# A change to a kernel

A Trainium2 kernel in Tile for eight cores. Each change is traced through the code before it is run; then its result is given, and at the end why.

## The inputs

From the reference program:

~~~python
D_MODEL = 1024
BATCH = 1
SEQ = 512
DEPTH = 1
NSA_HEADS = 8
NSA_KV_HEADS = 2
HEAD_DIM = 64
NSA_WIDTH = NSA_HEADS * HEAD_DIM
KV_WIDTH = NSA_KV_HEADS * HEAD_DIM
POOL_WIDTH = D_MODEL - NSA_WIDTH
POOL_GROUPS = 4
POOL_GROUP_DIM = POOL_WIDTH // POOL_GROUPS
POOL_WINDOWS = (2, 4, 8, 16)
N_GATES = 3 * NSA_HEADS
IN_WIDTH = NSA_WIDTH + 6 * KV_WIDTH + N_GATES + POOL_WIDTH
CMP_BLOCK = 32
CMP_STRIDE = 16
CMP_HIDDEN = 256
SLC_BLOCK = 64
SLC_COUNT = 16
WINDOW = 512
Q_BLOCK = 128
NEG = -1e30
FORCE = 1e6
N_BUCKETS = 32
MAX_DISTANCE = 128
PEER_HEADS = 8
PEER_KEYS = 128
PEER_EXPERTS = PEER_KEYS * PEER_KEYS
PEER_QDIM = 256
PEER_TOPK = 16
TOKEN_CHUNK = 128
ALPHA = (2 * DEPTH) ** 0.25
BETA = (8 * DEPTH) ** -0.25
LN_EPS = 1e-5
kernel_name = "nsa_pool_peer_hybrid_deepnorm"
_drawn_inputs = setup_float32
def setup_float32(seed: int = 0) -> dict:
    key = jax.random.key(0)
    ks = jax.random.split(key, 24)
    nrm = jax.random.normal
    L, D = DEPTH, D_MODEL
    f = CMP_BLOCK * HEAD_DIM
    return {
        "x": nrm(ks[0], (BATCH, SEQ, D), jnp.float32),
        "w_in": nrm(ks[1], (L, D, IN_WIDTH), jnp.float32) * D ** -0.5,
        "rel_table": nrm(ks[2], (N_BUCKETS, NSA_HEADS), jnp.float32) * 0.5,
        "cmp_pe_k": nrm(ks[3], (L, CMP_BLOCK, HEAD_DIM), jnp.float32) * 0.1,
        "cmp_pe_v": nrm(ks[4], (L, CMP_BLOCK, HEAD_DIM), jnp.float32) * 0.1,
        "cmp_k_w1": nrm(ks[5], (L, f, CMP_HIDDEN), jnp.float32) * f ** -0.5,
        "cmp_k_w2": nrm(ks[6], (L, CMP_HIDDEN, HEAD_DIM), jnp.float32) * CMP_HIDDEN ** -0.5,
        "cmp_v_w1": nrm(ks[7], (L, f, CMP_HIDDEN), jnp.float32) * f ** -0.5,
        "cmp_v_w2": nrm(ks[8], (L, CMP_HIDDEN, HEAD_DIM), jnp.float32) * CMP_HIDDEN ** -0.5,
        "pool_w": nrm(ks[9], (L, POOL_GROUPS, POOL_GROUP_DIM, POOL_GROUP_DIM), jnp.float32) * POOL_GROUP_DIM ** -0.5,
        "pool_scale": 1.0 + 0.02 * nrm(ks[10], (L, POOL_WIDTH), jnp.float32),
        "w_out": nrm(ks[11], (L, D, D), jnp.float32) * (D ** -0.5) * BETA,
        "ln1_g": 1.0 + 0.02 * nrm(ks[12], (L, D), jnp.float32),
        "ln1_b": 0.02 * nrm(ks[13], (L, D), jnp.float32),
        "peer_wq": nrm(ks[14], (L, D, PEER_HEADS * PEER_QDIM), jnp.float32) * D ** -0.5,
        "peer_subkeys": nrm(ks[15], (L, 2, PEER_KEYS, PEER_QDIM // 2), jnp.float32) * (PEER_QDIM // 2) ** -0.5,
        "peer_u": nrm(ks[16], (L, PEER_EXPERTS, D), jnp.float32) * D ** -0.5,
        "peer_v": nrm(ks[17], (L, PEER_EXPERTS, D), jnp.float32) * BETA,
        "ln2_g": 1.0 + 0.02 * nrm(ks[18], (L, D), jnp.float32),
        "ln2_b": 0.02 * nrm(ks[19], (L, D), jnp.float32),
    }
def setup_float32(seed=0):
    import zlib
    import numpy as np
    out = dict(_drawn_inputs(seed))
    spreads = {}
    factors = {'cmp_pe_k': 16.272, 'pool_scale': 2.671, 'ln2_g': 8.469, 'ln2_b': 8.28}
    for name, (base, spread) in spreads.items():
        noise = np.random.default_rng([zlib.crc32(name.encode()), seed]).standard_normal(out[name].shape)
        drawn = base * np.exp(spread * noise) if base else spread * noise
        out[name] = __import__('jax').numpy.asarray(drawn.astype(out[name].dtype))
    for name, factor in factors.items():
        out[name] = (out[name] * factor).astype(out[name].dtype)
    return out
def setup_inputs():
    return {k: jnp.asarray(v).astype(jnp.bfloat16) for k, v in setup_float32(0).items()}
~~~

## The kernel

This version passes the check below. Parts that the changes do not touch are left out, as marked.

~~~python
import math
import numpy as np
import ml_dtypes
from concourse import mybir
import concourse.bass as bass
AF = mybir.ActivationFunctionType
ALU = mybir.AluOpType
AX = mybir.AxisListType
BF = mybir.dt.bfloat16
F32 = mybir.dt.float32
F16 = mybir.dt.float16
I32 = mybir.dt.int32
PE, ACT, DVE, POOL, SP = mybir.EngineType.PE, mybir.EngineType.Activation, mybir.EngineType.DVE, mybir.EngineType.Pool, mybir.EngineType.SP
GROUPS = [list(range(8))]
CORES = ("core_a", "core_b", "hbm")
QUAD = ("core_b", "hbm")
ALPHA = 2.0 ** 0.25
EPS = 1e-5
WINDOWS = (2, 4, 8, 16)
RECTS = ((0, 1, 16), (1, 1, 8), (2, 2, 5), (4, 4, 3), (8, 8, 1))
NCAND = sum(na * nb for _, na, nb in RECTS)
def input_shard_spec():
    return {
        "rel_table": (None, CORES),
        "cmp_k_w1": (None, None, QUAD),
        "cmp_v_w1": (None, None, QUAD),
        "cmp_k_w2": (None, QUAD, None),
        "cmp_v_w2": (None, QUAD, None),
        "pool_scale": (None, CORES),
        "peer_wq": (None, None, CORES),
        "peer_u": (None, CORES, None),
        "peer_v": (None, CORES, None),
    }
def _bias_onehot():
    m = np.arange(1024)
    d = 511 - m
    dd = np.maximum(d, 0)
    large = 16 + (np.log(np.maximum(dd, 1).astype(np.float32) / np.float32(16)) / np.float32(math.log(8.0)) * np.float32(16)).astype(np.int32)
    bucket = np.where(dd < 16, dd, np.minimum(large, 31))
    oh = np.zeros((33, 1024), np.float32)
    for j in range(1024):
        oh[bucket[j] if d[j] >= 0 else 32, j] = 1.0
    return oh.astype(ml_dtypes.bfloat16)
def _pool_band():
    out = np.zeros((4, 128, 3, 128), np.float32)
    for w, win in enumerate(WINDOWS):
        s = np.arange(128)[:, None]
        t = np.arange(128)[None, :]
        inside = (s <= t) & (s > t - win)
        out[w, :, 0, :] = inside / np.minimum(t + 1, win) - (s == t)
        out[w, :, 1, :] = inside / win - (s == t)
        out[w, :, 2, :] = ((s - 128) > t - win) / win
    return out.astype(np.float16)
def kernel(tc, ins, outs):
# ... lines 55 to 58 left out
    sums_ = np.tile(np.eye(32, dtype=np.float32), (4, 4))
# ... lines 60 to 72 left out
    def after(inst, dep):
        tc.add_manual_dep(inst.ins, dep.ins.name, mybir.DependencyInfo(mybir.DependencyClass.Sync, mybir.DependencyReason.DATA), reason="order")
    with tc.sbuf_pool(name="w", bufs=1) as wp, tc.sbuf_pool(name="t", bufs=2) as tp, tc.psum_pool(name="ps", bufs=1) as pp:
        def bank(tag, bufs, shape=(128, 512), dt=F32):
            return pp.tile(list(shape), dt, name=f"ps_{tag}", tag=tag, bufs=bufs)
        tab = wp.tile([33, 1], BF, name="tab")
        dve.memset(tab[:], -1e30)
        oh = wp.tile([33, 1024], BF, name="oh", tag="oh")
        act.dma_start(out=oh[:], in_=coh[:, :])
        act.dma_start(out=tab[0:32, :], in_=ins["rel_table"][:, :])
        pe_n = wp.tile([32, 128], BF, name="pe_n")
        act.dma_start(out=pe_n[:, 0:64], in_=ins["cmp_pe_k"][0])
        act.dma_start(out=pe_n[:, 64:128], in_=ins["cmp_pe_v"][0])
        xT = wp.tile([128, 8, 512], BF, name="xT", tag="xT")
        sp.dma_start_transpose(out=xT[:], in_=x[:, :])
        early = wp.tile([128, 8192], BF, name="early", tag="uT1")
# ... lines 89 to 91 left out
        aid = act.partition_id()
        def wload(eng, dst, src, n):
            eng.dma_start(out=w[:, :, dst:dst + n], in_=wv[:, :, src])
        wload(act, 256, bass.ds(512 + (aid // 4) * 64, 64), 64)
# ... lines 96 to 105 left out
        w2 = wp.tile([128, 64], BF, name="w2")
        wz = wp.tile([128, 512], BF, name="wz")
        dve.memset(wz[:], 0.0)
        id16 = wp.tile([128, 128], F16, name="id16")
# ... lines 110 to 112 left out
        jrev = wp.tile([128, 128], BF, name="jrev")
        pool.dma_start(out=jrev[:], in_=cJ[:, :])
        kvg = wp.tile([128, 8], F32, name="kvg")
        pool.dma_start(out=kvg[:], in_=ckvg[bass.ds(gid // 4, 1), :].to_broadcast([128, 8]))
        gsel = wp.tile([128, 8], F32, name="gsel")
        pool.dma_start(out=gsel[:], in_=csel[bass.ds(gid, 1), :].to_broadcast([128, 8]))
        band = wp.tile([128, 3, 128], F16, name="band")
        pool.dma_start(out=band[:], in_=cband[bass.ds(gpg, 1), :, :, :].rearrange("o p a c -> p (o a) c"))
        poolw = wp.tile([128, 64], BF, name="poolw")
        pool.dma_start(out=poolw[:], in_=ins["pool_w"][0][bass.ds(gpg, 1), :, bass.ds((gid % 2) * 64, 64)].rearrange("o c d -> c (o d)"))
        psc = wp.tile([128, 1], BF, name="psc")
        pool.dma_start(out=psc[64:128, :], in_=ins["pool_scale"][:, :].rearrange("o d -> d o"))
        sums = wp.tile([128, 128], F32, name="sums")
        pool.dma_start(out=sums[:], in_=csums[:, :])
        qmask = wp.tile([128, 4], F32, name="qmask")
        pool.dma_start(out=qmask[:], in_=cqm[:, :])
        def warm(n, src):
            pw_ = bank("D", 1)
            for _ in range(n):
                pe.matmul(pw_[:], src[:, 0:128], src[:, 0:512], start=True, stop=True)
        grow = wp.tile([1, 1024], BF, name="grow")
        hank = wp.tile([128, 896], BF, name="hank")
        kcv = wp.tile([128, 544], F16, name="kcv")
        qT = wp.tile([128, 512], F16, name="qT")
        kT = wp.tile([128, 512], F16, name="kT")
        vz = wp.tile([128, 4, 256], F16, name="vz")
        gate = wp.tile([128, 4, 3], F32, name="gate")
        cat = [wp.tile([128, 256], F16, name=f"cat{th}") for th in range(2)]
        psf = wp.tile([128, 1], F32, name="psf")
        idb = wp.tile([128, 128], BF, name="idb")
        hid = wp.tile([128, 31], F16, name="hid")
        hb = wp.tile([128, 1], F32, name="hb")
        cmine = wp.tile([128, 32], F16, name="cmine")
        call = wp.tile([128, 8, 32], F16, name="call")
        lsum = wp.tile([128, 4, 3], F32, name="lsum")
        kcT = wp.tile([128, 31], F16, name="kcT")
        vcm = wp.tile([31, 64], F16, name="vcm")
        pcT = wp.tile([31, 4, 128], F16, name="pcT")
        spare = wp.tile([128, 1], F32, name="spare")
        dve.memset(cmine[:], 0.0)
        def project(ps, col, steps):
            for a in steps:
                pe.matmul(ps[:], w[:, a, col:col + 128], xT[:, a, :], start=a == 0, stop=a == 7)
        def compress_hidden():
            ph = bank("C", 2, (128, 33))
            for pos in range(32):
                for kv in range(2):
                    sl = slice(64 * kv, 64 * kv + 64)
                    pe.matmul(ph[sl, :], w1[sl, pos, :], kcv[sl, pos:pos + 513:16], start=pos == 0, stop=pos == 31)
            dve.tensor_copy(hb[:], ph[:, 32:33])
            act.activation(hid[:], ph[:, 0:31], AF.Gelu, bias=hb[:])
            act.activation(spare[:], wz[:, 0:1], AF.Exp)
        def compress_out():
            pk = bank("C", 2, (128, 31))
            for kv in range(2):
                sl = slice(64 * kv, 64 * kv + 64)
                pe.matmul(pk[sl, :], w2[sl, :], hid[sl, :], start=True, stop=True)
            done = dve.tensor_copy(cmine[:, 0:31], pk[:])
            with tc.collective(replica_groups=GROUPS, shared_outs=[call[:]], sems=1) as cc:
                cc.remote_dma_broadcast_einops(call[:], cmine[:], remote_sem=cc.sems[0], repeat="R p f -> S p R f")
                cc.wait_inc(cc.sems[0], 16, acquire=[call[:]])
            return done
        def values(i):
            ps = bank("A", 3)
            for a in range(8):
                pe.matmul(ps[:, 0:280], xT[:, a, 128 * i:128 * i + 128], w[:, a, 384:664], start=a == 0, stop=a == 7)
            (dve.tensor_copy if i < 2 else act.copy)(vz[:, i, :], ps[:, 0:256])
            act.copy(gts[i // 2][:, i % 2, :], ps[:, 256:280])
        def gates(th, gts):
            gm = tp.tile([128, 6, 8], F32, name="gm")
            dve.tensor_tensor(gm[:], gts[:].rearrange("p i (c h) -> p (i c) h", h=8), gsel[:].unsqueeze(1).to_broadcast([128, 6, 8]), op=ALU.mult)
            g = gate[:, 2 * th:2 * th + 2, :]
            dve.tensor_reduce(g.rearrange("p i c -> p (i c)"), gm[:], axis=AX.X, op=ALU.add)
            act.activation(g, g, AF.Exp, scale=-1.0)
            dve.tensor_scalar(g, g, 1.0, None, op0=ALU.add)
            dve.reciprocal(g, g)
        def pool_window(th):
            pz = bank("B", 2, (128, 256))
            for n in range(2):
                i = 2 * th + n
                o = pz[:, 128 * n:128 * n + 128]
                pe.matmul(o, vz[:, i, 128:256], band[:, 0 if i == 0 else 1, :], start=True, stop=i == 0)
                if i:
                    pe.matmul(o, vz[:, i - 1, 128:256], band[:, 2, :], start=False, stop=True)
            yT = tp.tile([128, 256], F16, name="yT")
            (act.copy if th else dve.tensor_copy)(yT[:], pz[:])
            return yT
        def pool_out(th, yT):
            pq = bank("B", 2, (128, 256))
            pe.matmul(pq[64:128, :], poolw[:], yT[:], start=True, stop=True)
            act.activation(cat[th][64:128, :], pq[64:128, :], AF.Copy, scale=psf[64:128, :])
        def compressed_kv():
            cw = wp.tile([128, 8, 32], F16, name="cw")
            dve.tensor_tensor(cw[:], call[:], kvg[:].unsqueeze(2).to_broadcast([128, 8, 32]), op=ALU.mult)
            cs_ = wp.tile([128, 31], F32, name="cs_")
            dve.tensor_reduce(cs_[:], cw[:, :, 0:31].rearrange("p r n -> p n r"), axis=AX.X, op=ALU.add)
            dve.tensor_copy(kcT[:], cs_[:])
        def compressed_scores():
            pc = bank("A", 3, (128, 4, 31))
            for i in range(4):
                pe.matmul(pc[:, i, :], qT[0:64, 128 * i:128 * i + 128], kcT[0:64, :], start=True, stop=False)
                j0 = 415 - 128 * i
                pe.matmul(pc[:, i, :], jrev[:], hank[:, j0:j0 + 481:16], start=False, stop=True)
            mc = wp.tile([128, 4], F32, name="mc")
            dve.tensor_reduce(mc[:], pc[:], axis=AX.X, op=ALU.max)
            dve.tensor_scalar(mc[:], mc[:], -1e20, None, op0=ALU.max)
            sc = wp.tile([128, 4, 31], F32, name="sc")
            dve.tensor_tensor(sc[:], pc[:], mc[:].unsqueeze(2).to_broadcast([128, 4, 31]), op=ALU.subtract)
            pcm = wp.tile([128, 4, 31], F16, name="pcm")
            act.activation(pcm[:], sc[:], AF.Exp)
            pvt = bank("B", 2, (31, 128), F16)
            pe.transpose(pvt[:], kcT[:], id16[:])
            dve.tensor_copy(vcm[:], pvt[:, 64:128])
            dve.tensor_reduce(lsum[:, :, 0], pcm[:], axis=AX.X, op=ALU.add)
            dve.tensor_scalar(lsum[:, :, 0], lsum[:, :, 0], 1e-30, None, op0=ALU.max)
            return pcm
        def compressed_probs(pcm):
            pct = bank("B", 2, (31, 4, 128), F16)
            for i in range(4):
                pe.transpose(pct[:, i, :], pcm[:, i, :], id16[:])
            dve.tensor_copy(pcT[:], pct[:])
        UNITS = ((1, 0), (1, 1), (0, 0), (0, 1), (3, 0), (3, 1), (2, 0), (2, 1))
        probs, probsT, heads, joined = {}, {}, {}, {}
        def dots(k):
            i, a = UNITS[k]
            n = 128 * (i + 1)
            sl = slice(64 * a, 64 * a + 64)
            ps = bank("A", 3)
            pe.matmul(ps[:, 0:n], qT[sl, 128 * i:128 * i + 128], kT[sl, 0:n], start=True, stop=False)
            pe.matmul(ps[:, 0:n], jrev[:], hank[:, 384 - 128 * i:512], start=False, stop=True)
            return ps
        def score(k, ps=None):
            i, a = UNITS[k]
            n = 128 * (i + 1)
            ps = ps or dots(k)
            nm = tp.tile([128, 1], F32, name="nm", bufs=4)
            dve.tensor_reduce(nm[:], ps[:, 0:n], axis=AX.X, op=ALU.max, negate=True)
            probs[k] = tp.tile([128, 512], F16, name="p", bufs=3)
            act.activation(probs[k][:, 0:n], ps[:, 0:n], AF.Exp, bias=nm[:], accum_out=lsum[:, i, 1 + a:2 + a])
        def turn(k):
            i, a = UNITS[k]
            pt = bank("B", 2, (128, 4, 128), F16)
            for kb in range(i + 1):
                pe.transpose(pt[:, kb, :], probs[k][:, 128 * kb:128 * kb + 128], id16[:])
            probsT[k] = tp.tile([128, 4, 128], F16, name="pT", bufs=3)
            if k % 2:
                dve.tensor_copy(probsT[k][:, 0:i + 1, :], pt[:, 0:i + 1, :])
            else:
                act.copy(probsT[k][:, 0:i + 1, :], pt[:, 0:i + 1, :])
        def weigh_values(k):
            i, a = UNITS[k]
            if k % 4 == 0:
                heads[i // 2] = bank("C", 2, (128, 2, 3, 64))
            for kb in range(i + 1):
                pe.matmul(heads[i // 2][:, i % 2, 1 + a, :], probsT[k][:, kb, :], vz[:, kb, 64 * a:64 * a + 64], start=kb == 0, stop=kb == i)
        def compressed_out(th):
            for n in range(2):
                pe.matmul(heads[th][:, n, 0, :], pcT[:, 2 * th + n, :], vcm[:], start=True, stop=True)
        def join(th):
            cf = tp.tile([128, 2, 3], F32, name="cf")
            dve.reciprocal(cf[:], lsum[:, 2 * th:2 * th + 2, :])
            dve.tensor_tensor(cf[:], cf[:], gate[:, 2 * th:2 * th + 2, :], op=ALU.mult)
            o1 = tp.tile([128, 2, 3, 64], F32, name="o1")
            dve.tensor_tensor(o1[:], heads[th][:], cf[:].unsqueeze(3).to_broadcast([128, 2, 3, 64]), op=ALU.mult)
            o2 = tp.tile([128, 2, 64], F32, name="o2")
            dve.tensor_tensor(o2[:], o1[:, :, 0, :], o1[:, :, 1, :], op=ALU.add)
            o3 = tp.tile([128, 2, 64], F16, name="o3")
            dve.tensor_tensor(o3[:], o2[:], o1[:, :, 2, :], op=ALU.add)
            return o3
        def nsa_out(th, o3):
            pn = bank("D", 1, (64, 256), F16)
            for n in range(2):
                pe.transpose(pn[:, 128 * n:128 * n + 128], o3[:, n, :], id16[:])
            act.copy(cat[th][0:64, :], pn[:])
        wo = wp.tile([128, 8, 1024], BF, name="wo", tag="wo")
        xq = wp.tile([128, 2, 256], BF, name="xq")
        gln = wp.tile([128, 4, 256], BF, name="gln")
        wq = wp.tile([128, 8, 256], BF, name="wq")
        skT = wp.tile([128, 2, 128], BF, name="skT")
        skn = wp.tile([128, 2, 128], BF, name="skn")
        uT = [wp.tile([128, 2, 8, 512], BF, name="uT0"), None]
        def load_u(a):
            if a == 2:
                uT[1] = wp.tile([128, 2, 8, 512], BF, name="uT1", tag="uT1")
            return sp.dma_start_transpose(out=uT[a // 2][:, a % 2], in_=ins["peer_u"][0][a * 512:(a + 1) * 512, :])
        def late_loads(dep):
            wov = ins["w_out"][0].rearrange("(h r p) d -> p h r d", h=2, p=64)
            def wo_part(c, hf):
                after(sp.dma_start(out=wo[64 * hf:64 * hf + 64, 4 * c:4 * c + 4, :], in_=wov[:, hf, 4 * c:4 * c + 4, :]), dep)
# ... lines 302 to 306 left out
            for th in range(2):
                after(pool.dma_start(out=xq[:, th, :], in_=x[bass.ds(256 * th + gid * 32, 32), :].rearrange("t (q c) -> q t c", q=4)), dep)
            for n, k in enumerate(("ln1_g", "ln1_b", "ln2_g", "ln2_b")):
                row = ins[k][:, :]
                after(pool.dma_start(out=gln[:, n, :], in_=bass.AP(row.tensor, row.offset, [[256, 4], [0, 32], [1, 256]])), dep)
            after(pool.dma_start(out=skn[:], in_=ins["peer_subkeys"][0].rearrange("h k d -> k h d")), dep)
        def subkeys():
            psk_ = bank("B", 2, (128, 2, 128), BF)
            for hf in range(2):
                pe.transpose(psk_[:, hf, :], skn[:, hf, :], idb[:])
            act.copy(skT[:], psk_[:])
        def router_loads():
            sp.dma_start(out=wq[:], in_=ins["peer_wq"][0].rearrange("(a p) c -> p a c", p=128))
        def to_tokens(th):
            crc = wp.tile([128, 8, 32], F16, name=f"crc{th}")
            with tc.collective(replica_groups=GROUPS, shared_outs=[crc[:]], sems=1) as cc:
                cc.remote_dma_broadcast_einops(crc[:], cat[th][:].rearrange("p (s f) -> p s f", s=8), remote_sem=cc.sems[0], rearrange="R p S f -> S p R f")
                cc.wait_inc(cc.sems[0], 16, acquire=[crc[:]])
            return crc
        def spread(st, tag):
            se = wp.tile([128, 4, 6], F32, name=f"se{tag}")
            dve.tensor_tensor(se[:], st[:].unsqueeze(1).to_broadcast([128, 4, 6]), qmask[:].unsqueeze(2).to_broadcast([128, 4, 6]), op=ALU.mult)
            return se
        def rstd_of(se, tag):
            pst = bank("C", 2, (128, 24))
            pe.matmul(pst[:], sums[:], se[:].rearrange("p q n -> p (q n)"), start=True, stop=True)
            mv = wp.tile([128, 2], F32, name=f"mv{tag}")
            dve.bn_aggr(mv[:], pst[:])
            rstd = wp.tile([128, 1], F32, name=f"rstd{tag}")
            dve.tensor_scalar(mv[:, 1:2], mv[:, 1:2], EPS, None, op0=ALU.add)
            pool.tensor_tensor(rstd[:], mv[:, 1:2], mhalf[:], op=ALU.pow)
            return mv[:, 0:1], rstd[:]
        hT = [None, None]
        hall = [None, None]
        def mix(th, crc):
            pm = bank("A", 3, (128, 256))
            for r in range(8):
                for q in range(4):
                    pe.matmul(pm[32 * q:32 * q + 32, :], crc[:, r, :], wo[:, r, 256 * q:256 * q + 256], start=r == 0, stop=r == 7, tile_position=(0, 32 * q))
            rr = wp.tile([128, 256], F32, name=f"rr{th}")
            dve.scalar_tensor_tensor(rr[:], xq[:, th, :], ALPHA, pm[:], op0=ALU.mult, op1=ALU.add)
            st1 = wp.tile([128, 6], F32, name=f"st1{th}")
            dve.bn_stats(st1[:], rr[:])
            se = spread(st1, f"a{th}")
            yield
            mu, rstd = rstd_of(se, f"a{th}")
            dve.scalar_tensor_tensor(rr[:], rr[:], mu, gln[:, 0, :], op0=ALU.subtract, op1=ALU.mult)
            yield
            nrm = wp.tile([128, 256], F16, name=f"nrm{th}")
            dve.scalar_tensor_tensor(nrm[:], rr[:], rstd, gln[:, 1, :], op0=ALU.mult, op1=ALU.add)
            yield
            ptr = bank("B", 2, (128, 2, 128), F16)
            for c in range(2):
                pe.transpose(ptr[:, c, :], nrm[:, 128 * c:128 * c + 128], id16[:])
            hT[th] = wp.tile([128, 8, 32], F16, name=f"hT{th}")
            dve.tensor_copy(hT[th][:].rearrange("p (q c) t -> p c q t", c=2), ptr[:].rearrange("p c (q t) -> p c q t", t=32))
        def share_h(th):
            hall[th] = wp.tile([128, 8, 256], F16, name=f"hall{th}", tag=("xT", "hall1")[th])
            with tc.collective(replica_groups=GROUPS, shared_outs=[hall[th][:]], sems=1) as cc:
                cc.remote_dma_broadcast_einops(hall[th][:], hT[th][:].rearrange("p a t -> p (a t)"), remote_sem=cc.sems[0], repeat="R p f -> S p R f")
                cc.wait_inc(cc.sems[0], 16, acquire=[hall[th][:]])
            hall[th] = hall[th][:].rearrange("p r (a t) -> p a r t", t=32)
        def query(th):
            qh = wp.tile([128, 2, 256], F16, name=f"qh{th}")
            for half in range(2):
                ps = bank("A", 3, (128, 256))
                for a in range(8):
                    pe.matmul(ps[:], wq[:, a, 128 * half:128 * half + 128], hall[th][:, a, :, :], start=a == 0, stop=a == 7)
                dst, src = qh[:, half, :].rearrange("p (g s a) -> p s g a", g=2, a=16), ps[:].rearrange("p (s g a) -> p s g a", g=2, a=16)
                if th or half:
                    act.copy(dst, src)
                else:
                    dve.tensor_copy(dst, src)
                yield qh
        mhalf = wp.tile([128, 1], F32, name="mhalf")
        pool.memset(mhalf[:], -0.5)
        gts = [wp.tile([128, 2, 24], F32, name=f"gts{th}") for th in range(2)]
        with tc.manual_schedule(engines={PE, ACT, DVE, POOL, SP}):
            for j in range(2):
                pg = bank("A", 3)
                pe.matmul(pg[0:1, :], tab[:], oh[:, 512 * j:512 * j + 512], start=True, stop=True)
                dve.tensor_copy(grow[:, 512 * j:512 * j + 512], pg[0:1, :])
            g0 = grow[0:1, 0:896]
            act.dma_start(out=hank[:], in_=bass.AP(g0.tensor, g0.offset, [list(g0.ap[0]), [1, 128], [1, 896]]))
            dve.tensor_copy(idb[:], id16[:])
            act.activation(spare[:], wz[:, 0:1], AF.Gelu)
            warm(4, wz)
            ps = bank("A", 3)
            project(ps, 256, range(8))
            ppe = bank("B", 2, (128, 32), BF)
            pe.transpose(ppe[:], pe_n[:], idb[0:32, 0:32])
            dve.tensor_copy(kcv[:, 0:512], ps[:])
            dve.tensor_copy(kcv[:, 512:544], ppe[:])
            ps = bank("A", 3)
            for a in range(8):
                for hf in range(2):
                    pe.matmul(ps[64 * hf:64 * hf + 64, :], w[:, a, 0:64], xT[:, a, :], start=a == 0, stop=a == 7)
            qdone = act.mul(qT[:], ps[:], 0.125)
            compress_hidden()
# ... lines 406 to 442 left out
            stage = mix(0, crc0)
            next(stage)
            values(3)
            turn(4)
            next(stage)
            gates(1, gts[1])
            score(6)
# ... lines 450 to 452 left out
            ps = dots(7)
            next(stage)
            warm(2, wz)
            turn(6)
            score(7, ps)
            next(stage, None)
            share_h(0)
            weigh_values(5)
# ... lines 461 to 469 left out
            q0 = query(0)
            next(q0)
            qh = next(q0)
        crc1 = to_tokens(1)
        load_u(2)
        load_u(3)
        TP = 16
        iot = wp.tile([128, 128, TP], F16, name="iot")
        pool.iota(iot[:], [[1, 128], [0, TP]], base=0, channel_multiplier=0, allow_small_or_imprecise_dtypes=True)
        iok = wp.tile([128, 4, 128], I32, name="iok")
        pool.iota(iok[:], [[0, 4], [1, 128]], base=0, channel_multiplier=0)
        ioc = wp.tile([128, 2, NCAND], I32, name="ioc")
        off = 0
        for a0, na, nb in RECTS:
            pool.iota(ioc[:, :, off:off + na * nb], [[0, 2], [16, na], [1, nb]], base=16 * a0, channel_multiplier=0)
            off += na * nb
        io16 = wp.tile([128, 2, 16, 32], F16, name="io16")
        pool.iota(io16[:], [[0, 2], [1, 16], [0, 32]], base=0, channel_multiplier=0, allow_small_or_imprecise_dtypes=True)
        v = [wp.tile([128, 8, 1024], BF, name=f"v{c}", tag=("v0", "wo")[c]) for c in range(2)]
        vv = ins["peer_v"][0].rearrange("(a p) d -> p a d", p=128)
        A = [wp.tile([128, 16, 256], BF, name=f"A{th}") for th in range(2)]
        lT = [None, None]
        lrc = [None, None]
        def gelu_pair(th, ep):
            ps = bank("A", 3, (128, 2, 256))
            for k in range(2):
                e = 2 * ep + k
                for a in range(8):
                    mm = pe.matmul(ps[:, k, :], uT[e // 8][:, e // 4 % 2, a, 128 * (e % 4):128 * (e % 4) + 128], hall[th][:, a, :, :], start=a == 0, stop=a == 7)
                if k == 0:
                    yield mm
            act.activation(A[th][:, 2 * ep:2 * ep + 2, :], ps[:], AF.Gelu)
            yield mm
        def scores(th, qh):
            ps = bank("B", 2, (128, 4, 128))
            for half in range(2):
                for g in range(2):
                    pe.matmul(ps[:, 2 * half + g, :], qh[:, half, 128 * g:128 * g + 128], skT[:, half, :], start=True, stop=True)
            return ps
        def route(th, ps):
            top = wp.tile([128, 2, 2, 16], F32, name=f"top{th}")
            spk = tp.tile([128, 4, 128], F32, name="spk", bufs=1)
            dve.scalar_tensor_tensor(spk[:].bitcast(I32), ps[:].bitcast(I32), -128, iok[:], op0=ALU.bitwise_and, op1=ALU.bitwise_or)
            yield
            for half in range(2):
                for g in range(2):
                    dve.max(top[:, half, g, 0:8], spk[:, 2 * half + g, :])
                    tmp = tp.tile([128, 128], F32, name="tmpm", bufs=4)
# ... lines 518 to 520 left out
            idi = tp.tile([128, 2, 32], I32, name="idi")
            dve.tensor_scalar(idi[:], top[:].rearrange("p a h k -> p a (h k)").bitcast(I32), 127, None, op0=ALU.bitwise_and)
            cand = tp.tile([128, 2, NCAND], F32, name="cand", bufs=1)
            off = 0
            for a0, na, nb in RECTS:
                dve.tensor_tensor(
                    cand[:, :, off:off + na * nb].rearrange("p h (a b) -> p h a b", b=nb),
                    top[:, 0, :, a0:a0 + na].unsqueeze(3).to_broadcast([128, 2, na, nb]),
                    top[:, 1, :, 0:nb].unsqueeze(2).to_broadcast([128, 2, na, nb]), op=ALU.add)
                off += na * nb
            cpk = tp.tile([128, 2, NCAND], F32, name="cpk", bufs=1)
            dve.scalar_tensor_tensor(cpk[:].bitcast(I32), cand[:].bitcast(I32), -256, ioc[:], op0=ALU.bitwise_and, op1=ALU.bitwise_or)
            best = tp.tile([128, 2, 16], F32, name="best")
            for g in range(2):
                dve.max(best[:, g, 0:8], cpk[:, g, :])
                tmp = tp.tile([128, NCAND], F32, name="tmpc", bufs=2)
# ... lines 537 to 539 left out
            lst = wp.tile([128, 2, 3, 16], F16, name=f"lst{th}")
            ge = tp.tile([128, 2, 16], F32, name="ge")
            dve.tensor_tensor(ge[:], best[:], best[:, :, 0:1].to_broadcast([128, 2, 16]), op=ALU.subtract)
            act.activation(ge[:], ge[:], AF.Tanh, scale=0.5)
            rki = tp.tile([128, 2, 32], I32, name="rki")
            bb = best[:].rearrange("p h k -> p (h k)").bitcast(I32)
            dve.tensor_scalar(rki[:, 0, :], bb, 255, 4, op0=ALU.bitwise_and, op1=ALU.logical_shift_right)
            dve.tensor_scalar(rki[:, 1, :], bb, 15, None, op0=ALU.bitwise_and)
            rkf = tp.tile([128, 2, 32], F16, name="rkf")
            dve.tensor_copy(rkf[:], rki[:])
            eq = tp.tile([128, 2, 16, 32], F16, name="eq", bufs=1)
            dve.tensor_tensor(eq[:], io16[:], rkf[:].unsqueeze(2).to_broadcast([128, 2, 16, 32]), op=ALU.is_equal)
            for l in range(2):
                el = eq[:, l].rearrange("p a (h k) -> p a h k", h=2)
                dve.tensor_tensor(el, el, idi[:, l, :].rearrange("p (h a) -> p a h", h=2).unsqueeze(3).to_broadcast([128, 16, 2, 16]), op=ALU.mult)
            for n in (8, 4, 2):
                dve.tensor_tensor(eq[:, :, 0:n, :], eq[:, :, 0:n, :], eq[:, :, n:2 * n, :], op=ALU.add)
            dve.tensor_tensor(lst[:, :, 0:2, :].rearrange("p h l k -> p l h k"), eq[:, :, 0, :].rearrange("p l (h k) -> p l h k", h=2), eq[:, :, 1, :].rearrange("p l (h k) -> p l h k", h=2), op=ALU.add)
            gx = tp.tile([128, 2, 16], F32, name="gx")
            dve.tensor_scalar(gx[:], ge[:], -1.0, 1.0, op0=ALU.mult, op1=ALU.add)
            dve.reciprocal(gx[:], gx[:])
            dve.scalar_tensor_tensor(gx[:], ge[:], 1.0, gx[:], op0=ALU.add, op1=ALU.mult)
            gs = tp.tile([128, 2], F32, name="gs")
            dve.tensor_reduce(gs[:], gx[:], axis=AX.X, op=ALU.add)
            dve.reciprocal(gs[:], gs[:])
            dve.tensor_tensor(lst[:, :, 2, :], gx[:], gs[:].unsqueeze(2).to_broadcast([128, 2, 16]), op=ALU.mult)
            lrc[th] = wp.tile([32, 3, 8, 16], F16, name=f"lrc{th}")
            with tc.collective(replica_groups=GROUPS, shared_outs=[lrc[th][:]], sems=1) as cc:
                for l in range(3):
                    cc.remote_dma_broadcast_einops(lrc[th][:, l], lst[:, :, l, :], remote_sem=cc.sems[0], rearrange="R (S a) g k -> S (g a) R k")
                cc.wait_inc(cc.sems[0], 48, acquire=[lrc[th][:]])
        def lists(th):
            plt = bank("C", 2, (128, 3, 32), F16)
            for l in range(3):
                pe.transpose(plt[:, l, :], lrc[th][:, l].rearrange("p r k -> p (r k)"), id16[0:32, 0:32])
            lT[th] = wp.tile([128, 3, 32], F16, name=f"lT{th}")
            dve.tensor_copy(lT[th][:], plt[:])
# ... lines 577 to 579 left out
        def masks_of(th, j):
            ts = slice(TP * j, TP * j + TP)
            def bc(l):
                return lT[th][:, l, ts].unsqueeze(1).to_broadcast([128, 128, TP])
            oab = wp.tile([128, 2, 128, TP], F16, name="oab", tag=f"oab{j}")
            oa, ob = oab[:, 0, :, :], oab[:, 1, :, :]
            first = dve.tensor_tensor(oa, iot[:], bc(0), op=ALU.is_equal)
            if weighed:
                after(first, weighed[-1])
            dve.tensor_tensor(ob, iot[:], bc(1), op=ALU.is_equal)
            weighed.append(dve.tensor_tensor(oa, oa, bc(2), op=ALU.mult))
            masks[th, j] = oa, ob
        def gates_of(th, j):
            oa, ob = masks[th, j]
            ws = tp.tile([128, 128, TP], BF, name="ws", bufs=2)
            for g in range(TP // 4):
                pw = bank("BC"[g % 2], 2, (128, 4, 128))
                for t in range(4):
                    pe.matmul(pw[:, t, :], ob[:, :, 4 * g + t], oa[:, :, 4 * g + t], start=True, stop=True)
                act.copy(ws[:, :, 4 * g:4 * g + 4].rearrange("p i t -> p t i"), pw[:])
            wr = wp.tile([128, 8, 16, TP], BF, name=f"wr{th}{j}", tag=f"wr{j}")
            with tc.collective(replica_groups=GROUPS, shared_outs=[wr[:]], sems=1) as cc:
                cc.remote_dma_broadcast_einops(wr[:].rearrange("p r i t -> p r (i t)"), ws[:].rearrange("p (s i) t -> p s (i t)", s=8), remote_sem=cc.sems[0], rearrange="R p S f -> S p R f")
                cc.wait_inc(cc.sems[0], 16, acquire=[wr[:]])
            wrs[th, j] = wr
        def weigh(th, j, e):
            av = A[th][:, e, :].rearrange("p (r j t) -> p r j t", r=8, t=TP)[:, :, j, :]
            dve.tensor_tensor(av, av, wrs[th, j][:, :, e, :], op=ALU.mult)
        with tc.manual_schedule(engines={PE, DVE, POOL}):
            r0 = route(0, scores(0, qh))
            stage = mix(1, crc1)
            tile0 = gelu_pair(0, 0)
            next(stage)
            next(r0)
            next(tile0)
            next(stage)
            next(r0)
            next(r0)
            next(stage)
            next(tile0)
            next(r0)
            next(stage, None)
            share_h(1)
        for _ in r0:
            pass
        STEPS = (
            (0, 1), (0, 2), (0, 3), "Q1", (1, 0), "L0", "M00", "S1", (1, 1), (1, 2), "W00", (1, 3), (0, 4), "T1",
            (0, 5), "M01", (0, 6), (0, 7), "L1", "M10", (1, 4), "W01", "V00", "V01", (1, 5), "W10", "M11", (1, 6), (1, 7))
        n = 1
        with tc.manual_schedule(engines={PE, ACT, DVE}):
            for step in STEPS:
                if step == "Q1":
                    qh, _ = query(1)
                elif step == "S1":
                    r1 = route(1, scores(1, qh))
                    for _ in range(6):
                        next(r1)
                elif step == "T1":
                    for _ in r1:
                        pass
                elif step[0] == "V":
                    for e in range(16):
                        weigh(int(step[1]), int(step[2]), e)
                elif step[0] == "L":
                    lists(int(step[1]))
                elif step[0] == "M":
                    masks_of(int(step[1]), int(step[2]))
                elif step[0] == "W":
                    gates_of(int(step[1]), int(step[2]))
                else:
                    _, mm = gelu_pair(*step)
                    if 3 <= n < 11:
                        c = n - 3
                        after(sp.dma_start(out=v[c // 4][:, 2 * (c % 4):2 * (c % 4) + 2, :], in_=vv[:, 2 * c:2 * c + 2, :]), mm)
                    n += 1
        ov = outs[0][0].rearrange("(h r t) (q c) -> h q t r c", h=2, t=32, q=4)
        def expert_out(th, q, cs):
            nc_ = len(cs)
            ps = bank("A", 3, (128, 2, 256))
            for k, c in enumerate(cs):
                dt_ = 2 * q + c
                for e in range(16):
                    pe.matmul(ps[:, k, :], v[e // 8][:, e % 8, 128 * dt_:128 * dt_ + 128], A[th][:, e, :], start=e == 0, stop=e == 15)
            so = tp.tile([128, 8, 2, 32], F16, name="so", bufs=2)
            act.copy(so[:, :, 0:nc_, :].rearrange("p s k t -> p k s t"), ps[:, 0:nc_, :].rearrange("p k (s t) -> p k s t", s=8))
            ro = wp.tile([128, 8, nc_, 32], F16, name=f"ro{th}{q}{cs[0]}")
            with tc.collective(replica_groups=GROUPS, shared_outs=[ro[:]], sems=1) as cc:
                cc.remote_dma_broadcast_einops(ro[:].rearrange("p r k t -> p r (k t)"), so[:, :, 0:nc_, :].rearrange("p s k t -> p s (k t)"), remote_sem=cc.sems[0], rearrange="R p S f -> S p R f")
                cc.wait_inc(cc.sems[0], 16, acquire=[ro[:]])
            return th, q, cs, ro
        def combine(part, py, last=False):
            th, q, cs, ro = part
            nc_ = len(cs)
            ht = hT[th][:, 2 * q + cs[0]:2 * q + cs[0] + nc_, :]
            tpos = (0, 32 * q)
            if last:
                ya = wp.tile([128, 32], F16, name="ya")
                dve.tensor_scalar(ya[:], ht[:, 0, :], ALPHA, None, op0=ALU.mult)
                o = py[32 * q:32 * q + 32, 128 * cs[0]:128 * cs[0] + 128]
                pe.matmul(o, ya[:], id16[:], start=True, stop=False, tile_position=tpos)
                for r in range(8):
                    pe.matmul(o, ro[:, r, 0, :], id16[:], start=False, stop=r == 7, tile_position=tpos)
                return
            rs = tp.tile([128, nc_, 32], F32, name=f"rs{nc_}")
            dve.tensor_reduce(rs[:], ro[:].rearrange("p r k t -> p k t r"), axis=AX.X, op=ALU.add)
            yc = tp.tile([128, nc_, 32], F16, name=f"yc{nc_}")
            dve.scalar_tensor_tensor(yc[:], ht, ALPHA, rs[:], op0=ALU.mult, op1=ALU.add)
            for k, c in enumerate(cs):
                pe.matmul(py[32 * q:32 * q + 32, 128 * c:128 * c + 128], yc[:, k, :], id16[:], start=True, stop=True, tile_position=tpos)
        def finish(th, py):
            st2 = wp.tile([128, 6], F32, name=f"st2{th}")
            dve.bn_stats(st2[:], py[:])
            se = spread(st2, f"b{th}")
            yield
            mu, rstd = rstd_of(se, f"b{th}")
            yy = wp.tile([128, 256], F32, name=f"yy{th}")
            dve.scalar_tensor_tensor(yy[:], py[:], mu, gln[:, 2, :], op0=ALU.subtract, op1=ALU.mult)
            yo = wp.tile([128, 256], BF, name=f"yo{th}")
            dve.scalar_tensor_tensor(yo[:], yy[:], rstd, gln[:, 3, :], op0=ALU.mult, op1=ALU.add)
            every = wp.tile([128, 8, 256], BF, name=f"every{th}", tag=("xT", "oab0")[th])
            with tc.collective(replica_groups=GROUPS, shared_outs=[every[:]], sems=1) as cc:
                cc.remote_dma_broadcast_einops(every[:], yo[:], remote_sem=cc.sems[0], repeat="R p f -> S p R f")
                cc.wait_inc(cc.sems[0], 16, acquire=[every[:]])
            for q in range(4):
                eng = sp if q % 2 == 0 else act
                eng.dma_start(out=ov[th, q], in_=every[32 * q:32 * q + 32, :, :])
        parts = [(0, q, (0, 1)) for q in range(4)] + [(1, q, (0, 1)) for q in range(3)] + [(1, 3, (0,)), (1, 3, (1,))]
        py = bank("D", 1, (128, 256))
        done = []
        with tc.manual_schedule(engines={PE}):
            for n, part in enumerate(parts):
                done.append(expert_out(*part))
                if n == 0:
                    gates_of(1, 1)
                    for j in range(2):
                        for e in range(16):
                            weigh(1, j, e)
                if 1 <= n <= 4:
                    combine(done[n - 1], py)
                if n == 4:
                    last = finish(0, py)
                    next(last)
                elif n == 5:
                    next(last, None)
                    py = bank("D", 1, (128, 256))
                elif n == 6:
                    combine(done[4], py)
                    combine(done[5], py)
                elif n == 8:
                    combine(done[6], py)
            combine(done[7], py)
            combine(done[8], py, last=True)
            for _ in finish(1, py):
                pass
~~~

## The check

Each version is built for the chip and then run in the instruction-level simulator with its race detector on. The run must end, and the outputs must be finite and agree with the reference within bounds. A version can fail by a data race, a semaphore race, a deadlock, NaN or inf, wrong values, a read of memory that it has not written, or a refusal by the build. The simulator fills memory that was never written with NaN and refuses most reads of bytes that still belong to an earlier tile. Tile gives a tile its slot at its first write; tiles of one tag take their slots in the order in which the code first writes them, while other ready work may be reordered; a deadlock over slots is found when the kernel is built. The race detector takes semaphore waits and drains, with what follows from them, as order. Queue order serves between TensorE's matmuls and transposes, except in the row-tile case below; on another engine it does not order a compute instruction's write after an earlier compute instruction's read, whatever the distance. It also counts as data races, when nothing orders them, two engines on one PSUM bank and 32-partition quadrant, reads included; two matmuls from different row tiles of one tiling mode into one bank and quadrant; and two Pool instructions in which different Q7 cores both read or both write the same 16 partitions, the cores being counted from each operand's start partition. A wait on an engine's compute instruction covers its earlier compute instructions. Most reads of SBUF or PSUM bytes last written under another tensor's name are refused, padding included.

## Change 1, to the kernel above

~~~diff
--- before.py
+++ after.py
@@ -623,8 +623,8 @@
         for _ in r0:
             pass
         STEPS = (
-            (0, 1), (0, 2), (0, 3), "Q1", (1, 0), "L0", "M00", "S1", (1, 1), (1, 2), "W00", (1, 3), (0, 4), "T1",
-            (0, 5), "M01", (0, 6), (0, 7), "L1", "M10", (1, 4), "W01", "V00", "V01", (1, 5), "W10", "M11", (1, 6), (1, 7))
+            (0, 1), (0, 2), (0, 3), "Q1", (1, 0), "L0", "M01", "S1", (1, 1), (1, 2), "W01", (1, 3), (0, 4), "T1",
+            (0, 5), "M00", (0, 6), (0, 7), "L1", "M11", (1, 4), "W00", "V01", "V00", (1, 5), "W11", "M10", (1, 6), (1, 7))
         n = 1
         with tc.manual_schedule(engines={PE, ACT, DVE}):
             for step in STEPS:
@@ -652,82 +652,123 @@
                         c = n - 3
                         after(sp.dma_start(out=v[c // 4][:, 2 * (c % 4):2 * (c % 4) + 2, :], in_=vv[:, 2 * c:2 * c + 2, :]), mm)
                     n += 1
-        ov = outs[0][0].rearrange("(h r t) (q c) -> h q t r c", h=2, t=32, q=4)
-        def expert_out(th, q, cs):
-            nc_ = len(cs)
-            ps = bank("A", 3, (128, 2, 256))
+        ov = outs[0][0].rearrange("(h r j t) (q c) -> h j q t r c", h=2, j=2, t=16, q=4)
+        GRP = ((0, slice(0, 32)), (1, slice(16, 32)), (1, slice(0, 16)))
+        def expert_out(g, q, cs, mid=None):
+            th, ts = GRP[g]
+            nc_, nt = len(cs), ts.stop - ts.start
+            ps = bank("A", 3, (128, 2, 8 * nt))
             for k, c in enumerate(cs):
                 dt_ = 2 * q + c
                 for e in range(16):
-                    pe.matmul(ps[:, k, :], v[e // 8][:, e % 8, 128 * dt_:128 * dt_ + 128], A[th][:, e, :], start=e == 0, stop=e == 15)
-            so = tp.tile([128, 8, 2, 32], F16, name="so", bufs=2)
+                    av = A[th][:, e, :].rearrange("p (r t) -> p r t", t=32)[:, :, ts]
+                    pe.matmul(ps[:, k, :], v[e // 8][:, e % 8, 128 * dt_:128 * dt_ + 128], av, start=e == 0, stop=e == 15)
+                if mid and k == 0:
+                    mid()
+            so = tp.tile([128, 8, 2, nt], F16, name=f"so{nt}", bufs=2)
             act.copy(so[:, :, 0:nc_, :].rearrange("p s k t -> p k s t"), ps[:, 0:nc_, :].rearrange("p k (s t) -> p k s t", s=8))
-            ro = wp.tile([128, 8, nc_, 32], F16, name=f"ro{th}{q}{cs[0]}")
+            ro = wp.tile([128, 8, nc_, nt], F16, name=f"ro{g}{q}{cs[0]}", tag=f"ro{(g % 2)}{q}{cs[0]}")
             with tc.collective(replica_groups=GROUPS, shared_outs=[ro[:]], sems=1) as cc:
                 cc.remote_dma_broadcast_einops(ro[:].rearrange("p r k t -> p r (k t)"), so[:, :, 0:nc_, :].rearrange("p s k t -> p s (k t)"), remote_sem=cc.sems[0], rearrange="R p S f -> S p R f")
                 cc.wait_inc(cc.sems[0], 16, acquire=[ro[:]])
-            return th, q, cs, ro
-        def combine(part, py, last=False):
-            th, q, cs, ro = part
-            nc_ = len(cs)
-            ht = hT[th][:, 2 * q + cs[0]:2 * q + cs[0] + nc_, :]
+            return g, q, cs, ro
+        def reduce(part):
+            g, q, cs, ro = part
+            th, ts = GRP[g]
+            nc_, nt = len(cs), ts.stop - ts.start
+            rs = tp.tile([128, nc_, nt], F32, name=f"rs{nc_}{nt}")
+            dve.tensor_reduce(rs[:], ro[:].rearrange("p r k t -> p k t r"), axis=AX.X, op=ALU.add)
+            if g == 1:
+                yc = yz[q]
+                dst = yc[:, :, ts]
+            else:
+                yc = tp.tile([128, nc_, nt], F16, name=f"yc{nc_}{nt}")
+                dst = yc[:]
+            dve.scalar_tensor_tensor(dst, hT[th][:, 2 * q + cs[0]:2 * q + cs[0] + nc_, ts], ALPHA, rs[:], op0=ALU.mult, op1=ALU.add)
+            return yc
+        def combine(part, py):
+            g, q, cs, ro = part
+            yc = reduce(part)
+            nt = yc.shape[-1]
+            for k, c in enumerate(cs):
+                pe.matmul(py[32 * q:32 * q + nt, 128 * c:128 * c + 128], yc[:, k, :], id16[:], start=True, stop=True, tile_position=(0, 32 * q))
+        def combine_last(part, py):
+            g, q, cs, ro = part
+            th, ts = GRP[g]
+            ya = wp.tile([128, 32], F16, name="ya")
+            dve.tensor_scalar(ya[:], hT[th][:, 2 * q + cs[0], :], ALPHA, None, op0=ALU.mult)
+            cc = slice(128 * cs[0], 128 * cs[0] + 128)
+            o = py[32 * q:32 * q + 16, cc]
             tpos = (0, 32 * q)
-            if last:
-                ya = wp.tile([128, 32], F16, name="ya")
-                dve.tensor_scalar(ya[:], ht[:, 0, :], ALPHA, None, op0=ALU.mult)
-                o = py[32 * q:32 * q + 32, 128 * cs[0]:128 * cs[0] + 128]
-                pe.matmul(o, ya[:], id16[:], start=True, stop=False, tile_position=tpos)
-                for r in range(8):
-                    pe.matmul(o, ro[:, r, 0, :], id16[:], start=False, stop=r == 7, tile_position=tpos)
-                return
-            rs = tp.tile([128, nc_, 32], F32, name=f"rs{nc_}")
-            dve.tensor_reduce(rs[:], ro[:].rearrange("p r k t -> p k t r"), axis=AX.X, op=ALU.add)
-            yc = tp.tile([128, nc_, 32], F16, name=f"yc{nc_}")
-            dve.scalar_tensor_tensor(yc[:], ht, ALPHA, rs[:], op0=ALU.mult, op1=ALU.add)
-            for k, c in enumerate(cs):
-                pe.matmul(py[32 * q:32 * q + 32, 128 * c:128 * c + 128], yc[:, k, :], id16[:], start=True, stop=True, tile_position=tpos)
-        def finish(th, py):
-            st2 = wp.tile([128, 6], F32, name=f"st2{th}")
+            pe.matmul(o, ya[:, ts], id16[:], start=True, stop=False, tile_position=tpos)
+            for r in range(8):
+                pe.matmul(o, ro[:, r, 0, :], id16[:], start=False, stop=r == 7, tile_position=tpos)
+        def finish(g, py):
+            th, ts = GRP[g]
+            st2 = wp.tile([128, 6], F32, name=f"st2{g}")
             dve.bn_stats(st2[:], py[:])
-            se = spread(st2, f"b{th}")
+            se = spread(st2, f"b{g}")
             yield
-            mu, rstd = rstd_of(se, f"b{th}")
-            yy = wp.tile([128, 256], F32, name=f"yy{th}")
+            mu, rstd = rstd_of(se, f"b{g}")
+            yy = wp.tile([128, 256], F32, name=f"yy{g}", tag=f"yy{g % 2}")
             dve.scalar_tensor_tensor(yy[:], py[:], mu, gln[:, 2, :], op0=ALU.subtract, op1=ALU.mult)
-            yo = wp.tile([128, 256], BF, name=f"yo{th}")
+            yo = wp.tile([128, 256], BF, name=f"yo{g}", tag=f"yo{g % 2}")
             dve.scalar_tensor_tensor(yo[:], yy[:], rstd, gln[:, 3, :], op0=ALU.mult, op1=ALU.add)
-            every = wp.tile([128, 8, 256], BF, name=f"every{th}", tag=("xT", "oab0")[th])
+            every = wp.tile([128, 8, 256], BF, name=f"every{g}", tag=("xT", "oab1", "oab0")[g])
+            rows = [slice(0, 128)] if g == 0 else [slice(32 * q + ts.start, 32 * q + ts.stop) for q in range(4)]
             with tc.collective(replica_groups=GROUPS, shared_outs=[every[:]], sems=1) as cc:
-                cc.remote_dma_broadcast_einops(every[:], yo[:], remote_sem=cc.sems[0], repeat="R p f -> S p R f")
-                cc.wait_inc(cc.sems[0], 16, acquire=[every[:]])
+                for rw in rows:
+                    cc.remote_dma_broadcast_einops(every[rw], yo[rw], remote_sem=cc.sems[0], repeat="R p f -> S p R f")
+                cc.wait_inc(cc.sems[0], 16 * len(rows), acquire=[every[:]])
             for q in range(4):
                 eng = sp if q % 2 == 0 else act
-                eng.dma_start(out=ov[th, q], in_=every[32 * q:32 * q + 32, :, :])
-        parts = [(0, q, (0, 1)) for q in range(4)] + [(1, q, (0, 1)) for q in range(3)] + [(1, 3, (0,)), (1, 3, (1,))]
-        py = bank("D", 1, (128, 256))
+                if g == 0:
+                    eng.dma_start(out=ov[th, :, q], in_=every[32 * q:32 * q + 32, :, :])
+                else:
+                    eng.dma_start(out=ov[th, ts.start // 16, q], in_=every[rows[q], :, :])
+        yz = [wp.tile([128, 2, 32], F16, name=f"yz{q}") for q in range(4)]
+        for q in range(4):
+            pool.memset(yz[q][:], 0.0)
+        py = [bank("D", 1, (128, 256))]
         done = []
         with tc.manual_schedule(engines={PE}):
-            for n, part in enumerate(parts):
-                done.append(expert_out(*part))
-                if n == 0:
-                    gates_of(1, 1)
-                    for j in range(2):
-                        for e in range(16):
-                            weigh(1, j, e)
-                if 1 <= n <= 4:
-                    combine(done[n - 1], py)
-                if n == 4:
-                    last = finish(0, py)
-                    next(last)
-                elif n == 5:
-                    next(last, None)
-                    py = bank("D", 1, (128, 256))
-                elif n == 6:
-                    combine(done[4], py)
-                    combine(done[5], py)
-                elif n == 8:
-                    combine(done[6], py)
-            combine(done[7], py)
-            combine(done[8], py, last=True)
-            for _ in finish(1, py):
+            def part(*a, **k):
+                done.append(expert_out(*a, **k))
+            part(0, 0, (0, 1))
+            gates_of(1, 0)
+            for j in (1, 0):
+                for e in range(16):
+                    weigh(1, j, e)
+            part(0, 1, (0, 1))
+            combine(done[0], py[0])
+            part(0, 2, (0, 1))
+            combine(done[1], py[0])
+            part(0, 3, (0, 1))
+            combine(done[2], py[0])
+            part(1, 0, (0, 1))
+            part(1, 1, (0, 1))
+            combine(done[3], py[0])
+            last = finish(0, py[0])
+            next(last)
+            part(1, 2, (0, 1))
+            next(last, None)
+            py.append(bank("D", 1, (128, 256)))
+            part(1, 3, (0, 1))
+            combine(done[4], py[1])
+            combine(done[5], py[1])
+            part(2, 0, (0, 1))
+            combine(done[6], py[1])
+            part(2, 1, (0, 1), mid=lambda: combine(done[7], py[1]))
+            last = finish(1, py[1])
+            next(last)
+            py.append(bank("B", 2, (128, 256)))
+            part(2, 2, (0, 1), mid=lambda: next(last, None))
+            part(2, 3, (0,))
+            combine(done[8], py[2])
+            combine(done[9], py[2])
+            part(2, 3, (1,))
+            combine(done[10], py[2])
+            combine(done[11], py[2])
+            combine_last(done[12], py[2])
+            for _ in finish(2, py[2]):
                 pass
~~~

### Trace

1. The hunks in order.
   - STEPS swaps j within each half: masks M01, M00, M11, M10; gates W01, W00, W11. V01 now precedes V00. Tags oab0/oab1 and wr0/wr1 are affected.
   - `ov` gains a dimension j. GRP defines three groups: 0 = (th 0, columns 0:32), 1 = (th 1, 16:32), 2 = (th 1, 0:16).
   - `expert_out`: A-bank tile of 8·nt columns, strided `av`, `so32`/`so16`, `ro` tags by g % 2, and a `mid` callback.
   - `reduce`/`combine`/`combine_last`: yz for group 1, yc of nt columns otherwise. Output goes to `py[32 * q:32 * q + nt, ...]`.
   - `finish`: yy and yo tags by g % 2; `every` on xT, oab1, oab0; remote sends by rows; output DMAs by group.
   - yz: four tiles, zeroed by Pool. py[0] and py[1] are on D, py[2] on B. The part loop is unrolled.

2. Does the new STEPS order keep each slot's reader before its next writer? oab1 is written by M01, read by W01, then rewritten by M11 and read by W11. oab0 is M00, W00, M10, then `gates_of(1, 0)` after part(0, 0). wr1 is W01, V01, W11; wr0 is W00, V00, `gates_of(1, 0)`. L0 precedes M01, and L1 precedes M11. Each reuse follows the last read in code order, so no slot cycle forms.

3. Are all weights of group 1 applied before its matmuls? The loop `for j in (1, 0)` weighs all 16 experts for both halves after part(0, 0). part(1, 0) comes three parts later. Column r·32 + 16 + t belongs to j = 1, which matches `weigh`'s `(r j t)` view and `ts = slice(16, 32)`. The values agree.

4. `expert_out` shapes. For g = 0, `av` is [128, 8, 32] into 256 columns. For g = 1 and 2 it is [128, 8, 16], stride 32, into 128 columns of `ps`, a (128, 2, 128) F32 tile of 1024 bytes in one bank. The two k regions each have a complete start/stop sequence, one after the other, so the second start clearing the bank's bits harms no open group. The callbacks run between the two sequences and write other banks (py or C). The A tile needs no extra slot inside a callback. This closes.

5. `ro` tags. ro00 and ro20 share `ro000`: 1024 bytes against 512. `combine(done[0])` reads the first before part(2, 0) writes the second. `ro030` is the same, with done[3] read long before part(2, 3, (0,)). `ro031` is new, 256 bytes. The remote write into a reused slot goes through `shared_outs`, as with the wr tags, so readiness is declared for the new tile. Total ro space falls; the other growth is small.

6. The done indices: 0–3 are group 0, 4–7 group 1, 8–10 are group 2 with q 0–2, 11 is (2, 3, (0,)) and 12 is (2, 3, (1,)). Combines 0–3 go to py[0], 4–7 to py[1], 8–11 to py[2]; `combine_last(done[12], py[2])` finishes. None is missed or repeated.

7. py[0]: yc is [128, 2, 32], so nt = 32 and `py[32 * q:32 * q + nt]` covers rows 0:32, 32:64, 64:96, 96:128, both column halves. All 128 × 256 elements are written before bn_stats.

8. py[1]: does bn_stats meet unwritten rows here? `reduce` returns `yz[q]`, shape [128, 2, 32], so nt = 32. Columns 0:16 are zeros from `pool.memset(yz[q][:], 0.0)`, and 16:32 come from DVE. The matmul writes all 32 rows of each quadrant, the unused rows as zeros. Zero variance plus EPS gives a finite rstd, so py[1] closes. D is free by then, because both reads of py[0] precede its first write in code order.

9. py[2]: the same question. For g = 2 `reduce` takes the else branch: `yc = tp.tile([128, nc_, nt], ...)` with nt = 16. The matmul is `py[32 * q:32 * q + nt, ...]`.
   - q = 0 writes rows 0:16, q = 1 rows 32:48, q = 2 rows 64:80.
   - q = 3, c = 0 writes rows 96:112, columns 0:128. `combine_last` uses `o = py[32 * q:32 * q + 16, cc]`, rows 96:112, columns 128:256, with `ya[:, ts]` of 16 columns.
   
   Rows 16:32, 48:64, 80:96 and 112:128 receive no write under this tile's name. There is no memset of py[2].

10. Could the matmul itself fill the rest of the quadrant? The Trainium skill's PSUM page states that the inactive partitions of a written quadrant get their bit set while the data is untouched. So 64 of 128 partitions keep the old bytes. The slot is tag B, with two buffers. Earlier tiles there include the `pw` tiles of `gates_of` at `"BC"[g % 2]` with g = 0 and 2, full 128-partition F32 tiles of 2048 bytes. The unwritten rows of py[2] therefore hold another tile's data.

11. Are those rows read? `finish(2, py[2])` runs `dve.bn_stats(st2[:], py[:])` over all 128 partitions, then `scalar_tensor_tensor(yy[:], py[:], ...)` over all 128. Row restriction begins only at `rows`, after yo. So the first bn_stats of finish(2) reads rows 16:32 of bytes last written by an earlier B tile. The check refuses such a read. On data alone the stale rows might be harmless: `sums` pairs only rows equal mod 32, so finite garbage in row 16 enters output rows 16, 48, 80, 112 only, which are never sent. That does not make the read permitted.

12. `finish` sends. For g = 1, four broadcasts of 16 rows each give 16 · 4 = 64, matching `16 * len(rows)`; three broadcasts for 48 is the form in `route`. Output DMAs read only `every[rows[q]]`, the received rows. `every1` on oab1 follows W11's reads, and `every2` on oab0 follows `gates_of(1, 0)`. For g = 0, `ov[th, :, q]` is [2, 16, 8, 256] against [32, 8, 256]: the same element order, and the gln load also splits partitions (4 × 32 rows into 128). Token h·256 + r·32 + j·16 + t is consistent.

13. PSUM engines and banks: py[2] is on B, rstd_of's pst on C, so no bank is shared. The matmuls on py differ only in column tile, with row tile 0 throughout. No row-tile conflict arises. Pool's yz memsets are to SBUF, and the later DVE writes depend on them by tile tracking.

14. Weighing: steps 2 to 8, 12 and 13 show no race, no cycle, no wrong index and no space problem. Step 11 is certain on every schedule: half the rows of py[2] are unwritten and bn_stats reads them. The slot has had earlier owners, so the read meets another tile's bytes before any output of group 2 is formed. The forecast is a refused read of stale PSUM bytes at `bn_stats` in finish(2); NaN or wrong values would come only if that read were let through.

Verdict before the run: it reads memory that it has not written, or goes out of bounds (chance of passing: 6 in 100).

### Result

The version read memory that it had not written, or went out of bounds.

~~~text
concourse.bass_interp.WorkerFailure: Worker process crashed during simulation: 1 (exit code 1), 2 (exit code 1), 3 (exit code 1), 4 (exit code 1), 5 (exit code 1), 7 (exit code 1)
Worker 1 raised RuntimeError: Attempt to read data for psum tensor ps_B_1943 (id: 103) accessed memory that's potentially conflicting with
- ps_B_1449 (line 77, id: 88)
(The other workers' errors are in this exception's `raised`, and on stderr.)
~~~

## Trying a fix

Step 11, with steps 9 and 10, found it. `ps_B_1943` fits `py[2]`, whose rows 16:32 of each quadrant `bn_stats` reads unwritten; `ps_B_1449` is the earlier B tile, and its line 77 is the return of `bank`. All 128 rows need a write under the new name; one memset also covers `combine_last`.

~~~diff
--- before.py
+++ after.py
@@ -763,4 +763,5 @@
             next(last)
             py.append(bank("B", 2, (128, 256)))
+            dve.memset(py[2][:], 0.0)
             part(2, 2, (0, 1), mid=lambda: next(last, None))
             part(2, 3, (0,))
~~~

The memset is the slot's first write and names every row; the later 16-row matmuls overwrite their own rows and leave the others zero. Zero rows give a finite rstd and are never sent. A first matmul clears bits, not data, so the zeros stay. Tile orders the memset before the matmuls on that bank. The space is unchanged and no slot cycle appears. What remains is a second fault hidden behind the refused read, in the partial-row broadcasts or output DMAs of `finish`. Chance of passing: 82 in 100.

The patched version passed the check.

The pass confirms that the unnamed rows were the fault, and that no second one stops the check; the patched version was not run on a chip. `dve.memset(py[2][:], 0.0)` cures the fault by giving every row a value. All of the change stays, but the matmuls on `py[2]` now wait for one more DVE write. Stationaries padded with zeros to 32 columns, in `reduce` and `combine_last`, with outputs of 32 rows, would be another place.

## Why change 1 failed

The deciding rule is the check's: most reads of SBUF or PSUM bytes last written under another tensor's name are refused, the read by `bn_stats` here among them. Before the change each q wrote 32 rows of `py`, in `combine` from a 32-column yc and in its last form from all of `ya`, so the full-height reads in `finish` met none of an earlier tile's bytes.

If the stale rows are finite, only the checker objects, since they reach no row that is sent; the memset then changes no sent value. The Trainium skill says inactive partitions keep their data untouched.

The trace in hindsight. The forecast was right and by the real cause. Step 9 decided it by listing the rows of py[2] that no matmul writes; step 10 ruled out the matmul filling them, and step 11 found the reader. These three hold.

The result bears out step 11's statement that a stale read is refused even where its data might be harmless. Steps 2, 5 and 12 rest partly on the builder's slot handling; the patched version keeps those lines and passed.

The trace named no second fault, and the run of the patched version showed none.

To carry over. When a tile of rows is split into smaller groups, compare the rows written to each accumulator with the rows its full-height reader takes; where a slot is reused, unsent rows that the reader takes still need a write under the new name.
